# A change to a kernel

A Trainium2 kernel in Tile. Each change is traced through the code before it is run; then its result is given, and at the end why.

## The inputs

From the reference program:

~~~python
D_MODEL = 1024
BATCH = 1
SEQ = 1024
DEPTH = 2
CHUNK = 64
Q_BLOCK = 128
CONV_K = 4
EPS = 1e-6
GLA_HEADS = 4
GLA_DK = 64
GLA_DV = 128
GLA_QK = GLA_HEADS * GLA_DK
GLA_WIDTH = GLA_HEADS * GLA_DV
GLA_GATE_RANK = 16
GLA_GATE_TEMP = 16.0
DIFF_HEADS = 4
DIFF_DH = 64
DIFF_DV = 2 * DIFF_DH
DIFF_QK = DIFF_HEADS * 2 * DIFF_DH
DIFF_WIDTH = DIFF_HEADS * DIFF_DV
MIX_WIDTH = GLA_WIDTH + DIFF_WIDTH
GLA_CONV_WIDTH = 2 * GLA_QK + GLA_WIDTH
SPLIT_SIZES = (GLA_QK, GLA_QK, GLA_WIDTH, GLA_GATE_RANK, GLA_WIDTH,
               DIFF_QK, DIFF_QK, DIFF_WIDTH, DIFF_WIDTH)
IN_WIDTH = 2 * GLA_QK + 2 * GLA_WIDTH + GLA_GATE_RANK + 2 * DIFF_QK + 2 * DIFF_WIDTH
DEPTH_2 = 1
MLA_HEADS = 8
MLA_Q_LORA = 256
MLA_KV_LORA = 128
MLA_NOPE_DIM = 64
MLA_ROPE_DIM = 32
MLA_V_DIM = 64
ROPE_THETA = 10000.0
SC_DIM = 256
SC_WIDTH = 3
SSD_HEADS = 4
SSD_HEAD_DIM = 64
SSD_GROUPS = 2
SSD_STATE = 128
SSD_CONV_WIDTH = 4
SSD_CHUNK = 128
FFN_DIM = 2816
FFN_CONV_WIDTH = 3
NORM_EPS = 1e-6
def setup_inputs(seed=0):
    out = dict(first_inputs(seed))
    for name, value in second_inputs(seed + 1).items():
        if name != "x":
            out[name + "_2"] = value
    return out
def setup_inputs(seed=0):
    import zlib
    import numpy as np
    out = dict(_drawn_inputs(seed))
    spreads = {}
    factors = {'norm_g': 5.982,
     'b_gk': 8.0,
     'gla_norm_g': 8.0,
     'qn_g': 8.0,
     'kn_g': 8.0,
     'lam_q1': 5.635,
     'lam_k1': 4.347,
     'lam_q2': 4.485,
     'lam_k2': 5.793,
     'diff_norm_g': 8.0,
     'norm_mix_post_2': 28.408,
     'norm_ffn_pre_2': 20.184,
     'norm_ffn_post_2': 40.248,
     'mla_q_norm_2': 8.0,
     'mla_kv_norm_2': 8.0,
     'ssd_conv_b_2': 25.193,
     'ssd_d_2': 62.608,
     'ssd_norm_2': 37.64,
     'ffn_conv_b_2': 19.897,
     'ssd_dt_bias_2': 8.0,
     'ssd_a_log_2': 5.022}
    for name, (base, spread) in spreads.items():
        noise = np.random.default_rng([zlib.crc32(name.encode()), seed]).standard_normal(out[name].shape)
        drawn = base * np.exp(spread * noise) if base else spread * noise
        out[name] = __import__('jax').numpy.asarray(drawn.astype(out[name].dtype))
    for name, factor in factors.items():
        out[name] = (out[name] * factor).astype(out[name].dtype)
    return out
~~~

## The kernel

This version passes the check below. Parts that the changes do not touch are left out, as marked.

~~~python
import math
from contextlib import ExitStack
import numpy as np
import concourse.bass as bass
import concourse.tile as tile
from concourse import mybir
from concourse.masks import make_identity
F32 = mybir.dt.float32
F32R = mybir.dt.float32r
BF16 = mybir.dt.bfloat16
I32 = mybir.dt.int32
AF = mybir.ActivationFunctionType
ALU = mybir.AluOpType
AX = mybir.AxisListType
PSUM = bass.MemoryType.PSUM
DRAM = bass.MemoryType.DRAM
P = 128
D = 1024
S = 1024
KT = D // P
HALF = 512
NF = 22
WR = 2
EPS = 1e-6
NEG = -1.0e30
MAGIC = float(0x5F3759DF)
PI_SAFE = 3.1415925
def _vec_index():
    off, idx = 0, {}
    def put(name, n):
        nonlocal off
        idx[name] = off
        off += n
# ... lines 34 to 60 left out
VIDX, NVEC = _vec_index()
def build(ctx, tc, io, out, upto=99, dbg=None):
    nc = tc.nc
    V, A, T, G = nc.vector, nc.scalar, nc.tensor, nc.gpsimd
    const = ctx.enter_context(tc.tile_pool(name="const", bufs=1))
    wpool = ctx.enter_context(tc.tile_pool(name="wpool", bufs=2))
    small = ctx.enter_context(tc.tile_pool(name="small", bufs=4))
    dpool = ctx.enter_context(tc.tile_pool(name="dpool", bufs=1, space=DRAM))
    vec = const.tile([P, NVEC], F32, name="vec")
    nc.sync.dma_start(vec, io["vec"])
    def col(name, i=0, p0=0, p1=P):
        j = VIDX[name] + i
        return vec[p0:p1, j:j + 1]
    def col_block(name):
        return vec[:, VIDX[name]:VIDX[name] + KT]
    ident = const.tile([P, P], F32, name="ident")
    make_identity(nc, ident)
    ident_b = const.tile([P, P], BF16, name="ident_b")
    V.tensor_copy(ident_b, ident)
    ones_d = const.tile([P, P], F32, name="ones_d")
    G.memset(ones_d, 1.0 / D)
    ones_h = const.tile([P, P], F32, name="ones_h")
    G.memset(ones_h, 1.0 / 128)
    bones = const.tile([P, P], F32R, name="bones")
# ... lines 85 to 87 left out
    sel = const.tile([P, 4, P], F32, name="sel")
    for j in range(4):
        V.tensor_copy(sel[:, j, :].rearrange("p (g c) -> p g c", c=32), ident[:, 32 * j:32 * j + 32].unsqueeze(1).to_broadcast([P, 4, 32]))
    half = const.tile([P, P], BF16, name="half")
    G.memset(half, 0.0)
    G.memset(half[0:64, 64:128], NEG)
    tri = const.tile([P, P], BF16, name="tri")
    G.memset(tri, 0.0)
    G.affine_select(out=tri, in_=tri, compare_op=ALU.is_ge, fill=NEG, base=0, pattern=[[-1, P]], channel_multiplier=1)
    trit = const.tile([P, P], BF16, name="trit")
    G.memset(trit, 0.0)
    G.affine_select(out=trit, in_=trit, compare_op=ALU.is_ge, fill=NEG, base=0, pattern=[[1, P]], channel_multiplier=-1)
    def rows(shape=(P, S), dt=F32):
        return dpool.tile(list(shape), dt)
    def transpose(dst, src):
        n = src.shape[0]
        T.transpose(dst, src, ident[:n, :n])
    def load_w(src, kt, m=P, pool=None, tag="w", bufs=3, tiles=None):
        hi, lo = tiles or ((pool or wpool).tile([P, kt, m], F32R, tag=tag + e, name="w" + e, bufs=bufs) for e in "hl")
        n = kt * m
        fh, fl = (t.rearrange("p k m -> p (k m)") for t in (hi, lo))
        for a in range(0, n, HALF):
            b = min(n, a + HALF)
            raw = wpool.tile([P, HALF], F32, tag="wr", name="wr", bufs=WR)[:, :b - a]
            nc.sync.dma_start(raw, src[:, a:b])
            with tc.high_priority(offset=150):
                A.activation(fh[:, a:b], raw, AF.Copy)
                V.tensor_tensor(fl[:, a:b], raw, fh[:, a:b].bitcast(F32), ALU.subtract)
        return hi, lo
    def mm3(ps, w, r, start, stop):
        (wh, wl), (rh, rl) = w, r
        T.matmul(ps, wh, rh, start=start, stop=False)
        T.matmul(ps, wh, rl, start=False, stop=False)
        T.matmul(ps, wl, rh, start=False, stop=stop)
    def split(hi, lo, src):
        A.activation(hi, src, AF.Copy)
        V.tensor_tensor(lo, src, hi.bitcast(F32), ALU.subtract)
    def rstd_y(pss, dsts, y, eps=None):
        b = pss[0].shape[1] // 32
        n = b * len(pss)
        x, t = (small.tile([P, 64], F32, tag=f"nw{i}", name=f"nw{i}", bufs=2)[:, :n] for i in range(2))
        for i, (ps, d) in enumerate(zip(pss, dsts)):
# ... lines 130 to 136 left out
        for _ in range(3):
# ... lines 138 to 140 left out
    def spread(dst, y):
        V.transpose(out=dst, in_=y.unsqueeze(2).to_broadcast([P, y.shape[1], 32]))
    def rstd(pss, dsts, eps=None):
        b = pss[0].shape[1] // 32
        y = small.tile([P, 64], F32, tag="nw2", name="nw2", bufs=2)[:, :b * len(pss)]
        rstd_y(pss, dsts, y, eps)
        for i, d in enumerate(dsts):
            spread(d, y[:, i * b:(i + 1) * b])
    def softmax_rows(bank, dst, nk, passes, mask, sums):
        scs = []
        mx = small.tile([P, 2], F32, tag="mx", name="mx")
# ... lines 152 to 162 left out
        if len(scs) == 2:
            V.tensor_tensor(nb, nb, mx[:, 1:2], ALU.min)
        for i, (sc, n0, n1) in enumerate(scs):
            A.activation(dst[:, n0:n1], sc[:, :n1 - n0], AF.Exp, bias=nb, accum_out=sums[:, i:i + 1])
    def hsl(hf):
        return slice(hf * HALF, (hf + 1) * HALF)
    HT, hpool = [], []
    for hf in range(2):
        hpool.insert(0, ExitStack())
        hp = hpool[0].enter_context(tc.tile_pool(name=f"H{hf}", bufs=1, side="right"))
        HT.insert(0, [hp.tile([P, KT, HALF], F32R, name=f"H{e}{hf}") for e in "hl"])
    def hk(k, c0, c1):
        hf, o = divmod(c0, HALF)
        return tuple(t[:, k, o:o + c1 - c0] for t in HT[hf])
    def gemm_cols(ps, w, c0, c1, m=P):
        hi, lo = w
        for k in range(KT):
            mm3(ps, (hi[:, k, :m], lo[:, k, :m]), hk(k, c0, c1), k == 0, k == KT - 1)
# ... lines 181 to 183 left out
    def norm_split(t, xm, k, c0, c1, r, gcol, shift=None):
        V.scalar_tensor_tensor(t, xm, gcol(k), r, ALU.mult, ALU.mult)
        hi, lo = hk(k, c0, c1)
        if shift is None:
            split(hi, lo, t)
        else:
            A.activation(hi, t, AF.Identity, bias=shift(k))
            V.scalar_tensor_tensor(lo, t, shift(k), hi.bitcast(F32), ALU.add, ALU.subtract)
    mods = [[const.tile([P, KT], F32, name=f"mod{l}{p}") for p in range(3)] for l in range(2)]
    g1s = [const.tile([P, KT], F32, name=f"g1_{l}") for l in range(2)]
    PRE = (2, 4, 5)
    pre = {}
    pres = ExitStack()
    with ExitStack() as es:
        prep = pres.enter_context(tc.tile_pool(name="prep", bufs=1, space=PSUM, reuse_waits="tile"))
        pool = es.enter_context(tc.tile_pool(name="init", bufs=1))
        xt = [pool.tile([P, S], F32, name=f"x{k}") for k in range(KT)]
        crow = pool.tile([P, D], F32, name="crow")
        nc.sync.dma_start(crow, io["c"].to_broadcast([P, D]))
        for k in range(KT):
            nc.sync.dma_start(xt[k], io["xT"][k])
        t = pool.tile([P, S], F32, tag="sq0", name="sq0", bufs=2)
        A.activation(t, crow, AF.Tanh, scale=0.5)
        V.scalar_tensor_tensor(crow, t, 1.0, crow, ALU.add, ALU.mult)
        for j in PRE:
            pre[j] = [prep.tile([P, HALF], F32, name=f"pre{j}{hf}") for hf in range(2)]
        pss = pre[PRE[-1]]
        for k in range(KT):
            t = pool.tile([P, S], F32, tag="sq0", name="sq0", bufs=2)
            A.activation(t, xt[k], AF.Square)
            for hf in range(2):
                T.matmul(pss[hf], ones_d, t[:, hsl(hf)], start=k == 0, stop=k == KT - 1)
        rs = [pool.tile([P, HALF], F32, name=f"rs{hf}") for hf in range(2)]
# ... lines 217 to 219 left out
        for k in range(KT):
            acs = []
            for part in range(2):
                wt = pool.tile([P, D], F32, tag="adw", name="adw", bufs=4)
                nc.sync.dma_start(wt, io["w_ada0"][part, k])
                ac = small.tile([P, 1], F32, tag="ac", name="ac")
                V.scalar_tensor_tensor(wt, wt, 0.5, crow, ALU.mult, ALU.mult, accum_out=ac)
# ... lines 227 to 230 left out
            if k == 0:
                for j in PRE:
                    wi[j] = load_w(io["w_in"][0, j], KT, pool=pool, tag="wi", bufs=len(PRE))
            for hf in range(2):
                t = pool.tile([P, HALF], F32, tag="nt", name="nt", bufs=2)
                norm_split(t, xt[k][:, hsl(hf)], k, hf * HALF, (hf + 1) * HALF, rs[hf], lambda k: g1s[0][:, k:k + 1], lambda k: mods[0][0][:, k:k + 1])
            for j in PRE:
                for hf in range(2):
                    mm3(pre[j][hf], (wi[j][0][:, k, :], wi[j][1][:, k, :]), hk(k, hf * HALF, (hf + 1) * HALF), k == 0, k == KT - 1)
    od = dpool.tile([KT, P, S], F32, name="od")
    mixers, mixps = ExitStack(), ExitStack()
    L = mixers.enter_context(tc.tile_pool(name="L", bufs=1, reuse_waits="tile"))
    def wk(dt=F32, shape=(P, S)):
        return L.tile(list(shape), dt, tag="w", name="w", bufs=9)
    def sh(dt=F32, shape=(P, HALF)):
        return L.tile(list(shape), dt, tag="s", name="s", bufs=8)
    def big(tag, dt=F32, shape=(P, S)):
        return L.tile(list(shape), dt, tag=tag, name=tag, bufs={"w": 9, "p": 4, "ev": 2, "z": 2, "ah": 2, "al": 2}.get(tag, 1))
    def long():
        return big("al", F32, (P, HALF))
    preu = {}
    for j in PRE:
        preu[j] = wk()
        for hf in range(2):
            A.activation(preu[j][:, hsl(hf)], pre[j][hf], AF.Copy)
    pres.close()
    pm = mixps.enter_context(tc.tile_pool(name="pm", bufs=1, space=PSUM, reuse_waits="tile"))
    pc = mixps.enter_context(tc.tile_pool(name="pc", bufs=3, space=PSUM, reuse_waits="tile"))
    pt = mixps.enter_context(tc.tile_pool(name="pt", bufs=2, space=PSUM, reuse_waits="tile"))
    px = mixps.enter_context(tc.tile_pool(name="px", bufs=1, space=PSUM, reuse_waits="tile"))
    g.one_mm = False
    turns = {}
    def turn(name, n):
        turns[name] = (turns.get(name, -1) + 1) % n
        return turns[name]
    def mm_tile():
        return pm.tile([P, HALF], F32, tag="mb" if not g.one_mm and turn("mm", 2) else "ma", name="mm")
    def sc_tile():
        if g.one_mm and turn("sc", 4) == 3:
            return pm.tile([P, HALF], F32, tag="mb", name="sc")
        return pc.tile([P, HALF], F32, tag="sc", name="sc")
    def proj_steps(src, dst):
        w = load_w(src, KT)
        for hf in range(2):
            ps = mm_tile()
            gemm_cols(ps, w, hf * HALF, (hf + 1) * HALF)
            A.activation(dst[:, hsl(hf)], ps, AF.Copy)
            yield
    def proj(src, dst):
        for _ in proj_steps(src, dst):
            pass
    def tokens(dst, src, scale=1.0):
        for q in range(2):
            ps = pt.tile([P, 4, P], F32, tag="tp", name="tp")
            for i in range(4):
                transpose(ps[:, i, :], src[:, (4 * q + i) * P:(4 * q + i + 1) * P])
            A.activation(dst[:, 4 * q:4 * q + 4, :], ps, AF.Copy, scale=scale)
    def silu2(z):
        for hf in range(2):
            t, zh = sh(), z[:, hsl(hf)]
            A.activation(t, zh, AF.Tanh, scale=0.5)
            V.scalar_tensor_tensor(zh, t, 1.0, zh, ALU.add, ALU.mult)
    def token_cols(v, n):
        ps = px.tile([P, 4] + list(n), F32, tag="ax", name="tc")
        for j in range(4):
            T.matmul(ps[:, j], sel[:, j, :], v, start=True, stop=True)
        return ps
    def group_rstd(srcs, ones, c0=0, c1=S, eps=None, scale=1.0):
        pss, rs = [], []
        for src in srcs:
            for a in range(c0, c1, HALF):
                n = min(HALF, c1 - a)
                ps = pt.tile([P, HALF], F32, tag="tp", name="ms")[:, :n]
                for i, u in enumerate(src):
                    sq = sh()[:, :n]
                    A.activation(sq, u[:, a:a + n], AF.Square, scale=scale)
# ... lines 307 to 311 left out
                    G.tensor_tensor(lo, sq, hi.bitcast(F32), ALU.subtract)
                    T.matmul(ps, ones, hi, start=True, stop=False)
                    T.matmul(ps, ones, lo, start=False, stop=True)
                pss.append(ps)
        for src in srcs:
# ... lines 317 to 320 left out
    def headnorm(os_, ones, gcol, zs, dsts, c0=0, c1=S, direct=False, eps=None):
        if eps is not None:
            e = small.tile([P, 32], F32, tag="ec", name="ec", bufs=2)[:, :(c1 - c0) // 32]
# ... lines 324 to 326 left out
        for o, z, dst in zip(os_, zs, dsts):
            for a in range(c0, c1, HALF):
# ... lines 329 to 334 left out
                else:
                    nc.sync.dma_start(od[dst][:, a:b], r)
    def load_o(k, c0, c1):
        raw = sh()[:, :c1 - c0]
        nc.sync.dma_start(raw, od[k][:, c0:c1])
        split(*hk(k, c0, c1), raw)
    def sumsq(acc, src, first):
        if first:
            A.activation(acc, src, AF.Square)
        else:
            t = sh()[:, :acc.shape[1]]
            A.activation(t, src, AF.Square)
            V.tensor_tensor(acc, acc, t, ALU.add)
    def col_mean(acc):
        ps = px.tile([P, HALF], F32, tag="ax", name="nps")[:, :acc.shape[1]]
        T.matmul(ps, ones_d, acc, start=True, stop=True)
        return ps
    def slabs(tiles, n):
        return [t[:, a:a + n] for t in tiles for a in range(0, S, n)][:KT]
    cact2 = big("x4")
    nc.sync.dma_start(cact2, io["c"].to_broadcast([P, D]))
    silu2(cact2)
    later = [(0, 2, k) for k in range(KT)] + [(1, p, k) for p in range(3) for k in range(KT)]
    def ada_later(layer):
        if not later or layer == 0 and later[0][:2] == (1, 2):
            return
        l, part, k = later.pop(0)
        ac = small.tile([P, 2], F32, tag="ac2", name="ac")
        for i in range(2):
            wt = sh()
            nc.sync.dma_start(wt, io["w_ada1"][3 * l + part - 2, k, i])
            V.scalar_tensor_tensor(wt, wt, 0.5, cact2[:, hsl(i)], ALU.mult, ALU.mult, accum_out=ac[:, i:i + 1])
        b = VIDX[f"b_ada{l}"] + part * KT + k
        V.scalar_tensor_tensor(mods[l][part][:, k:k + 1], ac[:, 0:1], vec[:, b:b + 1], ac[:, 1:2], ALU.add, ALU.add)
    def layer(l, xsrc, xdst):
        lam_init = 0.8 - 0.6 * math.exp(-0.3 * l)
        win = io["w_in"][l]
        def conv_silu(j, ci):
            u = preu.pop(j, None) if l == 0 else None
            if u is None:
                u = big("p")
                proj(win[j], u)
            acc = wk()
            cw = lambda tap: col(f"conv{l}", tap * 8 + ci)
            A.activation(acc, u, AF.Copy, scale=cw(3))
            for s in (1, 2, 3):
# ... lines 381 to 386 left out
        lp = small.tile([64, 2], F32, tag="lp", name="lp", bufs=1)
        V.tensor_tensor(lp[:, 0:1], vec[0:64, lv:lv + 1], vec[0:64, lv + 1:lv + 2], ALU.mult)
        V.tensor_tensor(lp[:, 1:2], vec[0:64, lv + 2:lv + 3], vec[0:64, lv + 3:lv + 4], ALU.mult)
        lps = px.tile([P, 2], F32, tag="ax", name="ax")
        T.matmul(lps, ones_d[0:64], lp, start=True, stop=True)
        le = small.tile([P, 2], F32, tag="le", name="le", bufs=1)
        A.activation(le, lps, AF.Exp, scale=float(D))
        nlam = const.tile([P, 1], F32, name=f"nlam{l}")
        V.scalar_tensor_tensor(nlam, le[:, 1:2], -lam_init, le[:, 0:1], ALU.add, ALU.subtract)
        dg = const.tile([P, 1], F32, name=f"dg{l}")
        V.tensor_scalar(dg, col(f"diff_g{l}"), 0.5 * (1.0 - lam_init), None, ALU.mult)
        qg = const.tile([P, 1], F32, name=f"qg{l}")
        V.tensor_scalar(qg, col(f"qn{l}"), 0.125, None, ALU.mult)
        kg = col(f"kn{l}")
        gg = const.tile([P, 1], F32, name=f"gg{l}")
        V.tensor_scalar(gg, col(f"gla_g{l}"), 0.5, None, ALU.mult)
        graw = wpool.tile([P, KT, 16], F32, tag="wr", name="wr", bufs=WR)
        nc.sync.dma_start(graw, io["w_glr"][l].rearrange("p (k m) -> p k m", k=KT))
        gw = big("vl", F32R, (P, KT, 32))
        A.activation(gw[:, :, 0:16], graw, AF.Copy)
        V.tensor_tensor(gw[:, :, 16:32], graw, gw[:, :, 0:16].bitcast(F32), ALU.subtract)
        glr = big("vh", F32, (32, S))
        for hf in range(2):
            ps = mm_tile()
            for k in range(KT):
                for i, x in enumerate(hk(k, hf * HALF, (hf + 1) * HALF)):
                    T.matmul(ps[:32], gw[:, k, :], x, start=k == 0 and i == 0, stop=k == KT - 1 and i == 1)
            A.activation(glr[:, hsl(hf)], ps[:32], AF.Copy)
        wgk = long()[0:32, 0:256]
        nc.sync.dma_start(wgk, io["w_gk"][l])
        GQ, GK, GV, GZ, DQ, DK, DV, DZ = 0, 2, 4, 8, 12, 16, 20, 24
        def gla_pair(p):
            mn = wk()
            ab = wk()
            for hf in range(2):
                ps = px.tile([P, HALF], F32, tag="ax", name="ax")
# ... lines 423 to 434 left out
            a = L.tile([P, 16], F32, tag="ga", name="ga", bufs=2)
# ... lines 436 to 439 left out
            V.scalar_tensor_tensor(kc, kc, 0.5, mn, ALU.mult, ALU.mult)
            kt = wk(shape=(P, 8, P))
            tokens(kt, kc)
            vts = []
            for j in range(2):
                vc = conv_silu(GV + 2 * p + j, 4 + 2 * p + j)
                vt = wk(shape=(P, 8, P))
                tokens(vt, vc, 0.5)
                vts.append(vt)
            Ss = [wk(shape=(P, 8, P)), wk(shape=(P, 8, P))]
            prev = None
            for t in range(8):
                for c in range(2):
                    n = 2 * t + c
                    rs = slice(64 * c, 64 * c + 64)
                    ups = px.tile([P, 2, P], F32, tag="ax", name="ax")
                    for j in range(2):
                        T.matmul(ups[:, j, :], kt[rs, t, :], vts[j][rs, t, :], start=True, stop=True)
                    cur = Ss[n // 8][:, n % 8, :]
                    for j in range(2):
                        hs = slice(64 * j, 64 * j + 64)
                        if n == 0:
                            V.tensor_copy(cur[hs], ups[hs, j, :])
                        else:
                            V.scalar_tensor_tensor(cur[hs], prev[hs], a[hs, n:n + 1], ups[hs, j, :], ALU.mult, ALU.add)
                    prev = cur
            qc = conv_silu(GQ + p, p)
            os_ = [wk(), wk()]
            for qt in range(4):
                qb = big("ah", F32, (P, 4, 2, 64))
# ... lines 470 to 474 left out
                ops = px.tile([P, 4, 2, 64], F32, tag="ax", name="ax")
# ... lines 476 to 487 left out
        def diff_prep(h):
            res = Ns()
            res.eps = small.tile([P, 8], F32, tag="el", name="el", bufs=2)
# ... lines 491 to 493 left out
            proj(win[DQ + h], q)
            for i, r in enumerate(group_rstd([[k], [q]], bones)):
                u, c = ((k, kg), (q, qg))[i // 2]
                u = u[:, hsl(i % 2)]
                V.scalar_tensor_tensor(u, u, c, r, ALU.mult, ALU.mult)
            res.k, res.q = [], []
            for a, b in sl:
                t = wk(F32R)
                A.activation(t[a], k[a], AF.Copy)
                V.tensor_tensor(t[b], k[a], t[a].bitcast(F32), ALU.subtract)
                res.k.append(t)
            for hf in range(2):
                hi, lo = wk(F32R), wk(F32R)
                for m, (a, b) in enumerate(sl):
                    A.activation(hi[a, hsl(m)], q[a, hsl(hf)], AF.Copy)
                    nc.gpsimd.dma_start(hi[b, hsl(m)], hi[a, hsl(m)])
# ... lines 510 to 513 left out
            res.vl = big("vl", F32R, (P, 8, P))
            w = load_w(win[DV + h], KT)
            for hf in range(2):
                mm, v = mm_tile(), sh()
                gemm_cols(mm, w, hf * HALF, (hf + 1) * HALF)
                A.activation(v, mm, AF.Copy)
                ps = pt.tile([P, 4, P], F32, tag="tp", name="tp")
# ... lines 521 to 524 left out
        def diff_attn(r, o, sb):
            attn = []
            for i in (2 * sb, 2 * sb + 1):
                nk = (i + 1) * P
                ls = small.tile([P, 2, 2], F32, tag="ls", name="ls")
# ... lines 530 to 538 left out
                cf = small.tile([P, 1], F32, tag="cf", name="cf")
# ... lines 540 to 544 left out
            def mm(kb, c0, ah, al, start, stop):
                mm3(pv[:, c0:], (r.vh[:, kb, :], r.vl[:, kb, :]), (ah, al), start, stop)
# ... lines 547 to 549 left out
        def out_part(c0, c1, xs):
# ... lines 551 to 553 left out
            for m in range(KT):
                w = load_w(io["w_out"][l, m], KT)
                ps = mm_tile()[:, :n]
                gemm_cols(ps, w, c0, c1)
                A.activation(xs[m], ps, AF.Copy, scale=gate[:, m:m + 1])
            for m in range(KT):
                xo = big("ah", F32, (P, HALF))[:, :n]
                nc.sync.dma_start(xo, xsrc[m][:, c0:c1])
                V.tensor_tensor(xs[m], xs[m], xo, ALU.add)
                nc.sync.dma_start(xdst[m][:, c0:c1], xs[m])
                sumsq(acc, xs[m], m == 0)
            r = long()[:, :n]
            rstd([col_mean(acc)], [r])
            for k in range(KT):
                if l == 0:
                    norm_split(sh()[:, :n], xs[k], k, c0, c1, r, lambda k: g1s[1][:, k:k + 1], lambda k: mods[1][0][:, k:k + 1])
                else:
                    norm_split(sh()[:, :n], xs[k], k, c0, c1, r, lambda k: col("mix_pre", k))
        gla_pair(0)
        gla_pair(1)
        for h in range(4):
            r = diff_prep(h)
            o = wk()
            if h < 3:
                for sb in range(4):
# ... lines 579 to 589 left out
        def operand(c0, c1):
            for k in range(7):
                load_o(k, c0, c1)
            headnorm([o], ones_h, dg, [z], [7], c0, c1, True, r.eps)
# ... lines 594 to 596 left out
        operand(HALF, S)
        out_part(0, HALF, slabs([big("ev"), big("ev"), wk(), wk()], HALF))
        out_part(HALF, S, slabs([wk() for _ in range(4)], HALF))
    def pv_tile():
        if turn("pv", 2) == 0:
            g.pv = px.tile([P, HALF], F32, tag="ax", name="pv")
        i = turns["pv"]
        return g.pv[:, 256 * i:256 * i + 256]
    def weighted(attn, sb, mm):
        last = 2 * sb
        for k0 in range(0, last + 2, 2):
            ah = big("ah", F32R, (P, 4, P))
            al = big("al", F32R, (P, 4, P))
            tp = pt.tile([P, 4, P], F32, tag="tp", name="tp")
            bs = [(kb, e) for kb in range(2) for e in range(2) if k0 < last or e >= kb]
            for c, (kb, e) in enumerate(bs):
                transpose(tp[:, c, :], attn[e][:, (k0 + kb) * P:(k0 + kb + 1) * P])
            n = len(bs)
            split(ah[:, :n], al[:, :n], tp[:, :n])
            for kb in range(2):
                c0 = P if n == 3 and kb else 0
                h, lo = (t.rearrange("p c q -> p (c q)")[:, 256 * kb:256 * kb + 256 - c0] for t in (ah, al))
                mm(k0 + kb, c0, h, lo, k0 + kb == 0, k0 + kb == last + 1)
    xd = dpool.tile([KT, P, S], F32, name="xd0")
    xd1 = dpool.tile([KT, P, S], F32, name="xd1")
    xd2 = dpool.tile([KT, P, S], F32, name="xd2")
    yff = [const.tile([P, 16], F32, name=f"yff{i}") for i in range(2)]
    layer(0, io["xT"], xd)
    layer(1, xd, xd1)
    FIRST = (0, NF, 1, NF + 1)
    first = {}
    def mix():
        SSD, SC, CQ, CKV, KR = 0, 8, 14, 16, 17
        win = io["w_in2"]
        qd = dpool.tile([8, 96, S], F32, name="qd")
        kd = dpool.tile([8, 64, S], F32, name="kd")
        krd = dpool.tile([32, S], F32, name="krd")
        vd = dpool.tile([8, P, 8, 64], F32, name="vd")
# ... lines 635 to 637 left out
        c1 = float(np.float32(6.28125))
# ... lines 639 to 641 left out
        for hf in range(2):
            pi_, ang, kq = sh(I32), sh(), sh()
            nc.sync.dma_start(pi_, io["pos"][0:1, hsl(hf)].to_broadcast([P, HALF]))
            V.tensor_copy(ang, pi_)
            V.tensor_scalar(ang, ang, col("inv_freq"), None, ALU.mult)
# ... lines 647 to 655 left out
        def latent(j, n, ones, gain, scale):
            us = []
            for i in range(n):
                u = big("ev")
                proj(win[j + i], u)
                us.append(u)
            res = [(wk(F32R), wk(F32R)) for _ in us]
            for hf, r in enumerate(group_rstd([us], ones, scale=scale)):
                for i, u in enumerate(us):
                    uh = u[:, hsl(hf)]
                    V.scalar_tensor_tensor(uh, uh, gain[:, i:i + 1], r, ALU.mult, ALU.mult)
                    split(res[i][0][:, hsl(hf)], res[i][1][:, hsl(hf)], uh)
            return res
        def up(ps, w, k0, lat, hf):
            for k, (hi, lo) in enumerate(lat):
                mm3(ps, (w[0][:, k0 + k, :], w[1][:, k0 + k, :]), (hi[:, hsl(hf)], lo[:, hsl(hf)]), k == 0, k == len(lat) - 1)
        def up_tile():
            return sc_tile() if turn("up", 5) > 1 else mm_tile()
        def load_up(nm, tag):
            return load_w(io[nm], 8, tiles=[big(tag, F32R, (P, 8, P)) for _ in range(2)])
        qgain = small.tile([P, 2], F32, tag="qg", name="qg", bufs=1)
        V.tensor_scalar(qgain, vec[:, VIDX["q_norm"]:VIDX["q_norm"] + 2], 96.0 ** -0.5, None, ALU.mult)
# ... lines 678 to 682 left out
        for hf in range(2):
# ... lines 684 to 686 left out
            V.tensor_tensor(t[64:96], t[64:96], u[64:96], ALU.add)
            nc.sync.dma_start(krd[:, hsl(hf)], t[64:96])
        for t in range(8):
            ps, e = up_tile(), sh()
            a, b = (c[:, t * P:(t + 1) * P] for c in ckv[0])
            vh, vl = (w[:, 4:8, :].rearrange("p k m -> p (k m)") for w in wkv)
            T.matmul(ps, a, vh, start=True, stop=False)
            T.matmul(ps, a, vl, start=False, stop=False)
            T.matmul(ps, b, vh, start=False, stop=True)
            A.activation(e, ps, AF.Copy)
            nc.sync.dma_start(vd[:, :, t, :].rearrange("h p c -> p h c"), e.rearrange("p (h c) -> p h c", h=8))
        for w, lat, dst in ((wkv, ckv, kd), (wqn, cq, qd)):
            for p in range(4):
                for hf in range(2):
                    ps, t = up_tile(), sh()
                    up(ps, w, p * len(lat), lat, hf)
                    A.activation(t, ps, AF.Copy)
                    nc.sync.dma_start(dst[2 * p:2 * p + 2, 0:64, hsl(hf)], t)
        for quad in range(2):
            for hf in range(2):
# ... lines 707 to 711 left out
                V.tensor_tensor(t, t, u, ALU.add)
                nc.sync.dma_start(qd[4 * quad:4 * quad + 4, 64:96, hsl(hf)], t)
        dt, ab, u1 = (big("p", F32, (4, S)) for _ in range(3))
        dtb = col("dt_bias", 0, 0, 4)
# ... lines 716 to 723 left out
        ea = small.tile([4, 1], F32, tag="ea", name="ea", bufs=1)
# ... lines 725 to 735 left out
        pick = small.tile([P, 4], F32R, tag="pick", name="pick", bufs=1)
        V.tensor_tensor(pick, ident[:, 0:4], ident[:, 32:36], ALU.add)
        dps = pt.tile([P, 2, 8, 4], F32, tag="tp", name="dps")
# ... lines 739 to 741 left out
        dtc, nacs, aend, wend, dec = (L.tile([P, 8, 4], F32, name=f"dt{i}") for i in range(5))
        V.tensor_copy(dtc, dps[:, 0])
        V.tensor_scalar(nacs, dps[:, 1], -1.0, None, ALU.mult)
        def acs_rows(ps, h, hf, mask):
            T.matmul(ps, pick[:, h:h + 1].to_broadcast([P, P]), acs2[:, hsl(hf)], start=True, stop=not mask)
            if mask:
                T.matmul(ps, ident_b, trit.unsqueeze(1).to_broadcast([P, 4, P]), start=False, stop=True)
        def conv_silu(ci):
            u = big("ev")
            proj(win[SSD + 2 + ci], u)
            acc = wk()
            cw = lambda tap: col("ssd_conv", tap * 6 + ci)
            A.activation(acc, u, AF.Identity, scale=cw(3), bias=col("ssd_conv_b", ci))
            for s_ in (1, 2, 3):
# ... lines 756 to 765 left out
        for gi in range(2):
            xs = conv_silu(gi)
            Bm = conv_silu(2 + gi)
            Cm = conv_silu(4 + gi)
            xt_ = wk(shape=(P, 8, P))
            bt = wk(shape=(P, 8, P))
            tokens(xt_, xs)
            tokens(bt, Bm)
            dcs = []
            E = big("p")
            for j in range(2):
                h = 2 * gi + j
                dc = wk(shape=(P, 8, P))
                for hf in range(2):
                    ps = px.tile([P, 4, P], F32, tag="ax", name="ax")
                    acs_rows(ps, h, hf, False)
                    V.tensor_copy(aend[:, 4 * hf:4 * hf + 4, h], ps[:, :, P - 1])
                    js = slice(64 * j, 64 * j + 64)
                    A.activation(E[js, hsl(hf)], ps[js].rearrange("p c t -> p (c t)"), AF.Exp)
                    ps2 = px.tile([P, 4, P], F32, tag="ax", name="ax")
# ... lines 786 to 799 left out
            for c in range(7):
                st = px.tile([P, P], F32, tag="ax", name="ax")
# ... lines 802 to 809 left out
            for hf in range(2):
                yo = pt.tile([P, 4, P], F32, tag="tp", name="yo")
# ... lines 812 to 822 left out
                yd = pc.tile([P, 4, P], F32, tag="sc", name="yd")
                for c in range(4):
                    cc = 4 * hf + c
                    gp = px.tile([P, P], F32, tag="ax", name="ax")
# ... lines 827 to 837 left out
            ys.append(y)
        for hf, r in enumerate(group_rstd([ys], ones_d, scale=2.0)):
            for gi in range(2):
                yh = ys[gi][:, hsl(hf)]
                V.scalar_tensor_tensor(yh, yh, col("ssd_norm", gi), r, ALU.mult, ALU.mult)
                nc.sync.dma_start(od[6 + gi][:, hsl(hf)], yh)
        def short_conv(i):
            cg = big("ev")
# ... lines 846 to 850 left out
            yield from proj_steps(win[SC + i], bg)
            cw = lambda tap: col("sc_conv", tap * 2 + i)
            for hf in range(2):
                a, b = hf * HALF, (hf + 1) * HALF
# ... lines 855 to 859 left out
                V.tensor_tensor(t, t, bg[:, a:b], ALU.mult)
                nc.sync.dma_start(od[4 + i][:, a:b], t)
        def head(h):
            r = Ns()
            r.j = h % 2
            if r.j == 0:
                g.rl = small.tile([P, 2, 8, 2], F32, tag="rl", name="rl", bufs=2)
                G.memset(g.rl[:, :, 0:4, 1], 0.0)
            r.rl, r.ls = g.rl, g.rl[:, r.j]
            for nm in ("q", "k"):
                hi, lo = wk(F32R, (96, S)), wk(F32R, (96, S))
                for hf in range(2):
                    raw = sh(F32, (96, HALF))
                    if nm == "q":
                        nc.sync.dma_start(raw, qd[h][:, hsl(hf)])
                    else:
                        nc.sync.dma_start(raw[0:64], kd[h][:, hsl(hf)])
                        nc.sync.dma_start(raw[64:96], krd[:, hsl(hf)])
                    split(hi[:, hsl(hf)], lo[:, hsl(hf)], raw)
                setattr(r, nm, (hi, lo))
            r.v = big(("vh", "vl")[r.j], F32R, (P, 8, P))
            vr = sh(F32, (P, 8, 64))
            nc.sync.dma_start(vr, vd[h])
            split(r.v[:, :, 0:64], r.v[:, :, 64:128], vr)
            return r
        def mla(r, o, sb):
# ... lines 886 to 894 left out
            def mm(kb, c0, ah, al, start, stop):
                T.matmul(pv[:, c0:], r.v[:, kb, :], ah, start=start, stop=False)
                T.matmul(pv[:, c0:], r.v[:, kb, :], al, start=False, stop=stop)
            weighted(attn, sb, mm)
            t2 = sh(F32, (64, HALF))[:, :256]
            A.activation(t2, pv[64:128], AF.Copy)
            V.tensor_tensor(o[64 * r.j:64 * r.j + 64, sb * 256:(sb + 1) * 256], pv[0:64], t2, ALU.add)
        def scaled(o, rl, c0, c1):
            b0, n = c0 // P, (c1 - c0) // P
            l = small.tile([P, 2, 8], F32, tag="lc", name="lc", bufs=2)[:, :, :n]
# ... lines 905 to 907 left out
            y = small.tile([P, 32], F32, tag="yl", name="yl", bufs=2)[:, :4 * n]
            for j in range(2):
                hs = slice(64 * j, 64 * j + 64)
                V.tensor_copy(y[hs].rearrange("p (i j) -> p j i", j=4), ps[hs, :, j, :])
            for i, a in enumerate(range(c0, c1, HALF)):
                t = sh()
                spread(t, y[:, 16 * i:16 * i + 16])
                V.tensor_tensor(t, t, o[:, a:a + HALF], ALU.mult)
                yield a, t
        def out_part(c0, c1, xs, other):
            hf, n = c0 // HALF, HALF
            acc = long()
            for m in range(KT):
                w = load_w(io["w_out2"][m], KT)
                ps = mm_tile()
                gemm_cols(ps, w, c0, c1)
# ... lines 924 to 930 left out
            for m in range(KT):
                nc.sync.dma_start(xos[m], xd1[m][:, c0:c1])
            for m in range(KT):
                xo = xos[m]
                V.scalar_tensor_tensor(xs[m], xs[m], col("mix_post", m), r, ALU.mult, ALU.mult)
                V.tensor_tensor(xs[m], xs[m], xo, ALU.add)
                hi, lo = hk(m, c0, c1)
                A.activation(hi, xs[m], AF.Copy, scale=col("ffn_pre", m))
                V.scalar_tensor_tensor(lo, xs[m], col("ffn_pre", m), hi.bitcast(F32), ALU.mult, ALU.subtract)
                nc.sync.dma_start(xd2[m][:, c0:c1], xs[m])
                sumsq(acc, xs[m], m == 0)
            rstd_y([col_mean(acc)], [sh()], yff[hf])
        def operand(c0, c1, o):
            for k in (0, 1, 4, 5, 6, 7):
                load_o(k, c0, c1)
            split(*hk(3, c0, c1), next(scaled(o, r0.rl, c0, c1))[1])
        def take(steps, n=1):
            for _ in range(n):
                next(steps, None)
        g.one_mm = True
        heads = {0: head(0)}
        os_ = {}
        for pair in range(3):
            o = os_[pair] = big("z")
            for h in (2 * pair, 2 * pair + 1):
                heads[h + 1] = head(h + 1)
                if h in (2, 4):
                    for a, t in scaled(os_[pair - 1], heads[h - 2].rl, 0, S):
                        nc.sync.dma_start(od[pair - 1][:, a:a + HALF], t)
                for sb in range(4):
                    mla(heads[h], o, sb)
            if pair < 2:
                take(short_conv(pair), 99)
        r0, r1 = heads[6], head(7)
        for a, t in scaled(os_[2], heads[4].rl, 0, S):
            split(*hk(2, a, a + HALF), t)
        o = big("z")
        for r in (r0, r1):
            for sb in (0, 1):
                mla(r, o, sb)
        operand(0, HALF, o)
        g.one_mm = False
        for r in (r0, r1):
            for sb in (2, 3):
                mla(r, o, sb)
        operand(HALF, S, o)
        four = lambda: [big("ev"), big("ev"), big("p"), big("x4")]
        ws = lambda: [wk() for _ in range(4)]
        take(out_part(0, HALF, slabs(four(), HALF), ws), 99)
        for j, tags in zip(FIRST[2:], (("z", "z"), ("vh", "vl"))):
            first[j] = load_w(io["w_up"][j], KT, tiles=[big(t, F32R, (P, KT, P)) for t in tags])
        take(out_part(HALF, S, slabs(ws(), HALF), four), 99)
    mix()
    mixps.close()
    with ExitStack() as es:
        pm = es.enter_context(tc.tile_pool(name="Fpm", bufs=4, space=PSUM, reuse_waits="tile"))
        pd = es.enter_context(tc.tile_pool(name="Fpd", bufs=3, space=PSUM, reuse_waits="tile"))
        px = es.enter_context(tc.tile_pool(name="Fpx", bufs=1, space=PSUM, reuse_waits="tile"))
        u_tile = wk
        def cv_tile():
            return big("ev" if turn("cv", 3) else "x4")
        pre2 = {j: u_tile() for j in FIRST}
        ws = {j: first.get(j) or load_w(io["w_up"][j], KT) for j in FIRST}
        rff = wk()
        for hf in range(2):
            spread(rff[:, hsl(hf)], yff[hf])
        def up_half(w, u, hf):
            ps = pm.tile([P, HALF], F32, tag="mm", name="mm")
            gemm_cols(ps, w, hf * HALF, (hf + 1) * HALF)
            V.tensor_tensor(u[:, hsl(hf)], ps, rff[:, hsl(hf)], ALU.mult)
        def conv(j, u, c0, c1):
            acc = cv_tile()[:, :c1 - c0]
            cw = lambda tap: col("ffn_conv", tap * 2 * NF + j)
            A.activation(acc, u[:, c0:c1], AF.Identity, scale=cw(2), bias=col("ffn_conv_b", j))
            for s_ in (1, 2):
                o = s_ if c0 == 0 else 0
                V.scalar_tensor_tensor(acc[:, o:], u[:, c0 + o - s_:c1 - s_], cw(2 - s_), acc[:, o:], ALU.mult, ALU.add)
            return acc
        def g_tiles():
            tile_ = (lambda dt: big("z", dt)) if turn("g", 3) == 2 else wk
            return tile_(F32R), tile_(F32R)
        def gated(f, ug, uu, gh, gl, c0, c1):
            ga = conv(f, ug, c0, c1)
            ua = conv(NF + f, uu, c0, c1)
            A.activation(ga, ga, AF.Silu)
            V.tensor_tensor(ga, ga, ua, ALU.mult)
            split(gh[:, c0:c1], gl[:, c0:c1], ga)
        def load_d(f):
            return load_w(io["w_down"][f], 1, D, tiles=[big("p", F32R, (P, 1, D)) for _ in range(2)])
        ya = {}
        def yat(m, c0, c1):
            hf, o = divmod(c0, HALF)
            if (m, hf) not in ya:
                if m < 6:
                    ya[m, hf] = sh() if m < 4 else big(("ah", "al")[m - 4], F32, (P, HALF))
                else:
                    y = big(("vh", "vl")[m - 6])
                    ya[m, 0], ya[m, 1] = y[:, hsl(0)], y[:, hsl(1)]
            return ya[m, hf][:, o:o + c1 - c0]
        def down(gs, m, c0, c1, first):
            n = c1 - c0
            ps = pd.tile([P, HALF], F32, tag="dn", name="dn")[:, :n]
            for i, (gh, gl, w) in enumerate(gs):
                ms = slice(m * P, (m + 1) * P)
                mm3(ps, (w[0][:, 0, ms], w[1][:, 0, ms]), (gh[:, c0:c1], gl[:, c0:c1]), i == 0, i == 1)
            y = yat(m, c0, c1)
            if first:
                V.tensor_copy(y, ps)
            else:
                V.tensor_tensor(y, ps, y, ALU.add)
        for hf in range(2):
            for j in FIRST:
                up_half(ws[j], pre2[j], hf)
        def up_tile(j):
            u = pre2.pop(j, None)
            if u is None:
                w = load_w(io["w_up"][j], KT)
                u = u_tile()
                for hf in range(2):
                    up_half(w, u, hf)
            return u
        for f0 in range(0, NF - 2, 2):
            gs = []
            for f in (f0, f0 + 1):
                ug = up_tile(f)
                uu = up_tile(NF + f)
                gh, gl = g_tiles()
                gated(f, ug, uu, gh, gl, 0, S)
                gs.append((gh, gl))
            gs = [(gh, gl, load_d(f0 + i)) for i, (gh, gl) in enumerate(gs)]
            for m in range(KT):
                for hf in range(2):
                    down(gs, m, hf * HALF, (hf + 1) * HALF, f0 == 0)
        last = (NF - 2, NF - 1)
        us = {j: u_tile() for f in last for j in (f, NF + f)}
        gs = [g_tiles() for f in last]
        sqt = [t.bitcast(F32) for t in g_tiles()]
        xo = {}
        def ups(hf):
            for i, f in enumerate(last):
                for j in (f, NF + f):
                    up_half(load_w(io["w_up"][j], KT), us[j], hf)
                gated(f, us[f], us[NF + f], gs[i][0], gs[i][1], hf * HALF, (hf + 1) * HALF)
        def downs(c0, c1, on_pe):
            n = c1 - c0
            ps = px.tile([P, HALF], F32, tag="ax", name="nps")[:, :n]
            if not on_pe:
                acc = cv_tile()[:, :n]
            for m in range(KT):
                down(gs, m, c0, c1, False)
                y = yat(m, c0, c1)
                t = sqt[m % 2][:, hsl(m // 2 % 2)][:, :n]
                A.activation(acc if m == 0 and not on_pe else t, y, AF.Square)
                if on_pe:
                    T.matmul(ps, ones_d, t, start=m == 0, stop=m == KT - 1)
                elif m:
                    V.tensor_tensor(acc, acc, t, ALU.add)
            if not on_pe:
                T.matmul(ps, ones_d, acc, start=True, stop=True)
            return ps
        def scale_of(ps):
            r = cv_tile()[:, :ps.shape[1]]
            rstd([ps], [r])
            return r
        def finish(c0, c1, r):
            for m in range(KT):
                y = yat(m, c0, c1)
                V.scalar_tensor_tensor(y, y, col("ffn_post", m), r, ALU.mult, ALU.mult)
                V.tensor_tensor(y, y, xo[m, c0 // HALF][:, c0 % HALF:c0 % HALF + c1 - c0], ALU.add)
                nc.sync.dma_start(out[m][:, c0:c1], y)
        ups(0)
        gs = [gs[i] + (load_d(f),) for i, f in enumerate(last)]
        hpool[0].close()
        xp = es.enter_context(tc.tile_pool(name="X", bufs=1, side="right", reuse_waits="tile"))
        for h in range(2):
            xt = xp.tile([P, KT, HALF], F32, name=f"xo{h}")
            for m in range(KT):
                xo[m, h] = xt[:, m, :]
                nc.sync.dma_start(xo[m, h], xd2[m][:, hsl(h)])
        ups(1)
        ps = downs(0, HALF, False)
        r1 = scale_of(ps)
        ps = downs(HALF, HALF + 256, True)
        r2 = scale_of(ps)
        ps3 = downs(HALF + 256, S, True)
        finish(0, HALF, r1)
        finish(HALF, HALF + 256, r2)
        finish(HALF + 256, S, scale_of(ps3))
    hpool[1].close()
    mixers.close()
    if dbg is not None:
        src = {1: xd, 2: xd1, 25: xd2}.get(upto, od)
        for k in range(KT):
            nc.sync.dma_start(dbg[k], src[k])
def _cols(w, cols, kt):
    m = w[:, cols]
    return np.ascontiguousarray(m.reshape(kt, P, -1).transpose(1, 0, 2).reshape(P, -1))
def _chan(v):
    return np.asarray(v).reshape(-1, P).T
def _rep(v):
    v = np.asarray(v).reshape(-1)
    return np.tile(v, P // v.size)[:, None]
def _pad(v, p0=0):
    r = np.zeros((P, 1), np.float32)
    v = np.asarray(v).reshape(-1)
    r[p0:p0 + v.size, 0] = v
    return r
def layout(inputs):
    i = {k: np.asarray(v) for k, v in inputs.items()}
    a = {}
    vec = np.zeros((P, NVEC), np.float32)
    def put(name, arr):
        vec[:, VIDX[name]:VIDX[name] + arr.shape[1]] = arr
    put("c", _chan(i["c"]))
    for l in range(2):
        put(f"norm_g{l}", _chan(i["norm_g"][l]))
        put(f"b_ada{l}", _chan(i["b_ada"][l]))
        put(f"conv{l}", np.concatenate([_chan(i["conv_w"][l, t]) for t in range(4)], 1))
        put(f"b_gk{l}", _chan(i["b_gk"][l]))
        put(f"qn{l}", _rep(i["qn_g"][l]))
        put(f"kn{l}", _rep(i["kn_g"][l]))
        put(f"gla_g{l}", _chan(i["gla_norm_g"][l]))
        put(f"diff_g{l}", _chan(i["diff_norm_g"][l]))
        put(f"lam{l}", np.concatenate([_pad(i[n][l]) for n in ("lam_q1", "lam_k1", "lam_q2", "lam_k2")], 1))
    for nm in ("mix_pre", "mix_post", "ffn_pre", "ffn_post"):
        put(nm, _chan(i[f"norm_{nm}_2"][0]))
    a["xT"] = np.ascontiguousarray(i["x"][0].T).reshape(KT, P, S)
    ada = i["w_ada"].reshape(2, D, 3, KT, P).transpose(0, 2, 3, 4, 1).reshape(6, KT, P, D)
    a["w_ada0"] = ada[:2]
    a["w_ada1"] = ada[2:].reshape(4, KT, P, 2, HALF).transpose(0, 1, 3, 2, 4)
    a["c"] = i["c"]
# ... lines 1162 to 1185 left out
    a["w_out2"] = np.stack([_cols(i["w_out_2"][0], np.arange(c, c + P), KT) for c in range(0, D, P)])
    a["w_up"] = np.stack([_cols(i["ffn_w_up_2"][0], np.arange(c, c + P), KT) for c in range(0, 2 * NF * P, P)])
    a["w_down"] = i["ffn_w_down_2"][0].reshape(NF, P, D)
    a["pos"] = i["positions_2"]
    put("q_norm", _chan(i["mla_q_norm_2"][0]))
# ... lines 1191 to 1205 left out
def kernel(**inputs):
    import concourse.bacc as bacc
    from concourse.bass_utils import run_bass_kernel_spmd
    arrays = {f"in_{k}_dram": v for k, v in layout(inputs).items()}
    nc = bacc.Bacc("TRN2", target_bir_lowering=False, num_devices=1)
    io = {k[3:-5]: nc.dram_tensor(k, v.shape, mybir.dt.from_np(v.dtype), kind="ExternalInput").ap() for k, v in arrays.items()}
    out = nc.dram_tensor("out_0_dram", (KT, P, S), F32, kind="ExternalOutput").ap()
    with tile.TileContext(nc) as tc, ExitStack() as ctx:
        build(ctx, tc, io, out)
    r = run_bass_kernel_spmd(nc, [arrays], core_ids=[0])
    return np.ascontiguousarray(np.asarray(r.results[0]["out_0_dram"]).reshape(D, S).T).reshape(1, S, D)
~~~

## The check

Each version is built for the chip and then run in the instruction-level simulator with its race detector on. The run must end, and the outputs must be finite and agree with the reference within bounds. A version can fail by a data race, a semaphore race, a deadlock, NaN or inf, wrong values, a read of memory that it has not written, or a refusal by the build. The simulator fills memory that was never written with NaN and refuses most reads of bytes that still belong to an earlier tile. Tile gives a tile its slot at its first write; tiles of one tag take their slots in the order in which the code first writes them, while other ready work may be reordered; a deadlock over slots is found when the kernel is built.

## Change 1, to the kernel above

~~~diff
--- before.py
+++ after.py
@@ -1049,27 +1049,33 @@
                 for hf in range(2):
                     up_half(w, u, hf)
             return u
-        for f0 in range(0, NF - 2, 2):
+        def pair_down(gs, f0, hfs):
+            for hf in hfs:
+                for m in range(KT):
+                    down(gs, m, hf * HALF, (hf + 1) * HALF, f0 == 0)
+        def pair(f0, tiles):
             gs = []
             for f in (f0, f0 + 1):
                 ug = up_tile(f)
                 uu = up_tile(NF + f)
-                gh, gl = g_tiles()
+                gh, gl = tiles()
                 gated(f, ug, uu, gh, gl, 0, S)
                 gs.append((gh, gl))
-            gs = [(gh, gl, load_d(f0 + i)) for i, (gh, gl) in enumerate(gs)]
-            for m in range(KT):
-                for hf in range(2):
-                    down(gs, m, hf * HALF, (hf + 1) * HALF, f0 == 0)
+            return [(gh, gl, load_d(f0 + i)) for i, (gh, gl) in enumerate(gs)]
+        for f0 in range(0, NF - 4, 2):
+            pair_down(pair(f0, g_tiles), f0, range(2))
+        ahead = iter([[wk(F32R), wk(F32R)], [big("z", F32R), big("z", F32R)]])
+        before = pair(NF - 4, lambda: next(ahead))
         last = (NF - 2, NF - 1)
         us = {j: u_tile() for f in last for j in (f, NF + f)}
-        gs = [g_tiles() for f in last]
-        sqt = [t.bitcast(F32) for t in g_tiles()]
+        sqt = [u_tile() for _ in range(2)]
         xo = {}
         def ups(hf):
-            for i, f in enumerate(last):
+            for f in last:
                 for j in (f, NF + f):
                     up_half(load_w(io["w_up"][j], KT), us[j], hf)
+        def gates(hf):
+            for i, f in enumerate(last):
                 gated(f, us[f], us[NF + f], gs[i][0], gs[i][1], hf * HALF, (hf + 1) * HALF)
         def downs(c0, c1, on_pe):
             n = c1 - c0
@@ -1099,21 +1105,30 @@
                 V.tensor_tensor(y, y, xo[m, c0 // HALF][:, c0 % HALF:c0 % HALF + c1 - c0], ALU.add)
                 nc.sync.dma_start(out[m][:, c0:c1], y)
         ups(0)
-        gs = [gs[i] + (load_d(f),) for i, f in enumerate(last)]
         hpool[0].close()
         xp = es.enter_context(tc.tile_pool(name="X", bufs=1, side="right", reuse_waits="tile"))
-        for h in range(2):
-            xt = xp.tile([P, KT, HALF], F32, name=f"xo{h}")
-            for m in range(KT):
-                xo[m, h] = xt[:, m, :]
-                nc.sync.dma_start(xo[m, h], xd2[m][:, hsl(h)])
-        ups(1)
+        gs = [[xp.tile([P, S], F32R, name=f"g{e}{i}") for e in "hl"] for i in range(2)]
+        gates(0)
+        gs = [(*gs[i], load_d(f)) for i, f in enumerate(last)]
+        xt = xp.tile([P, KT, HALF], F32, name="xo0")
+        for m in range(KT):
+            xo[m, 0] = xt[:, m, :]
+            nc.sync.dma_start(xo[m, 0], xd2[m][:, hsl(0)])
+        pair_down(before, NF - 4, (0,))
         ps = downs(0, HALF, False)
         r1 = scale_of(ps)
+        finish(0, HALF, r1)
+        ups(1)
+        gates(1)
+        for m in range(0, KT, 2):
+            t = u_tile()
+            for i in range(2):
+                xo[m + i, 1] = t[:, hsl(i)]
+                nc.sync.dma_start(xo[m + i, 1], xd2[m + i][:, hsl(1)])
+        pair_down(before, NF - 4, (1,))
         ps = downs(HALF, HALF + 256, True)
         r2 = scale_of(ps)
         ps3 = downs(HALF + 256, S, True)
-        finish(0, HALF, r1)
         finish(HALF, HALF + 256, r2)
         finish(HALF + 256, S, scale_of(ps3))
     hpool[1].close()
~~~

### Trace

1. The diff, in order.
 - Main loop: the body becomes `pair(f0, tiles)` and `pair_down(gs, f0, hfs)`. The range shrinks to `NF - 4`, and `down` now iterates halves outside and `m` inside. Tags touched include "w", "z", "p", "dn", "s", "ah", "al", "vh", "vl".
 - `ahead` / `before`: pair 18, 19 is computed with explicit tiles (two "w", two "z"), and its `down` calls are deferred.
 - `sqt`: two "w" tiles replace bitcast `g_tiles`. `gs` for the last pair is no longer built here.
 - `ups` loses its `gated` call, which moves to `gates(hf)`.
 - Tail: the last pair's `g` tiles come from pool "X" (four [P, S]). `load_d` for 20 and 21 comes after `gates(0)`. `xo0` stays in "X", and the second half of `xo` goes into four "w" tiles.
 - Tail order: `pair_down(before, …, (0,))`, `downs(0, HALF)`, `finish(0)`, `ups(1)`, `gates(1)`, `pair_down(before, …, (1,))`, then the two `downs` on quarter widths.

2. Loop reorder. Does the first trip still create every `y` before it is added to? With f0 = 0, `first` is true for all 16 (m, hf) pairs, so `V.tensor_copy(y, ps)` writes each slice. `yat(6, 0, 512)` makes "vh" and fills `ya[6, 0]` and `ya[6, 1]`; the later hf = 1 trip writes the second half itself. Eight `sh()` tiles fill the "s" ring of 8, and two "ah" plus two "al" fit their 2. At f0 = 16 all are adds. This closes on the `if first:` line.

3. The `g_tiles` turns. Nine pairs give 18 calls, numbered 0 to 17. Call 16 has turn 1 and gives "w"; call 17 has turn 2 and gives "z". Can `ahead`'s "z" pair, first written in `gated(19, …)`, get the two "z" slots? The older pair is last read by `pair_down(…, 16, range(2))`, which is coded earlier and depends on nothing later. It closes there.

4. The "w" ring holds 9. At `downs(0, HALF)` the live tiles are gh and gl of f = 18 (2), `rff` (1), `us` (4) and `sqt` (2), which is 9 exactly. The `ug`/`uu` tiles of pair 18 die in their `gated`. Do the four `t = u_tile()` for `xo` fit afterwards? `us` is last read in `gates(1)` and `rff` in `ups(1)`, both coded before those DMAs, so five slots are free for four tiles. The ring has no spare but is not exceeded.

5. Pool "X" on the right. `hpool[0].close()` frees two [P, KT, HALF] tiles of 8 × 512 × 4 = 16,384 bytes, so 32,768. The new content is 4 × 4,096 + 16,384 = 32,768 bytes, the same as the two former `xo` tiles. The closed half is `HT[0]`, used through `hk` for columns 0 to 511; `ups(0)` reads it before the close, and `ups(1)` uses `HT[1]`. No growth.

6. `gates(1)` calls `conv` with c0 = 512, so `o = 0` and the read is `u[:, 512 - s_:1024 - s_]`. Columns 510 and 511 were written by `ups(0)` and 512 on by `ups(1)`. `gated` writes halves of the "X" tiles, and `downs(0, HALF)` reads only columns 0 to 511, which `gates(0)` wrote. The `sqt` slices are written by `A.activation(…, AF.Square)` before the matmul or add that reads them. All are F32 in SBUF, legal for the engines used.

7. The "p" ring, whose `bufs` entry is `"p": 4`. `load_d` is `tiles=[big("p", F32R, (P, 1, D)) for _ in range(2)]`, so each call takes two slots. `pair` for f0 = 18 ends in `return [(gh, gl, load_d(f0 + i)) …]`: load_d(18) and load_d(19) take all four slots.
 Who reads them last? `down` runs `mm3(ps, (w[0][:, 0, ms], w[1][:, 0, ms]), …)` with `w` from `before`. Both `pair_down(before, NF - 4, (0,))` and `pair_down(before, NF - 4, (1,))` walk m = 0…7, so every one of the four tiles is read again in the second call. None is released before it.

8. Between those, `gs = [(*gs[i], load_d(f)) for i, f in enumerate(last)]` asks for load_d(20) and load_d(21): four more "p" tiles. Their first write is `A.activation(fh[:, a:b], raw, AF.Copy)` inside `load_w`. That write must wait for a release, and the release follows `pair_down(before, …, (1,))`. In the former code the pair's `down` calls all came ahead of the next `load_d`, so four slots sufficed; here eight are wanted at once.

9. Could the scheduler save this by running `pair_down(before, …, (1,))` early, while load_d(20) waits? Its operands, the `before` gates over 0 to S, are ready. But each `down` makes `pd.tile([P, HALF], F32, tag="dn", …)`, a ring of 3. Tiles of one tag are first written in code order. The "dn" sequence is eight for `before` half 0, then eight for `downs(0, HALF, False)`, and only later eight for `before` half 1.
 The first "dn" of `downs(0, …)` is written at i = 0 by `mm3` with `w` = load_d(20), whose tiles have no slot. So the half-1 "dn" tiles cannot be first written before that one.

10. The cycle: load_d(20) first write → needs a "p" slot → needs the half-1 `pair_down(before)` matmuls → their "dn" tiles come after those of `downs(0, …)` → those matmuls read load_d(20). No timing opens it, since every edge is a slot count, a tag order or a data dependence. Freeing "dn" banks does not help, because the ring is blocked by order, not by occupancy.

11. Does anything else release "p" earlier? Other "p" users, such as `conv_silu`, the dt work, `E` and `four()`, are all in the mixers and finished long before. Pairs 0 to 17 release theirs in their own `pair_down`. Nothing shortens the life of load_d(18) and load_d(19).

12. Remaining places. `finish(0, HALF, r1)` now precedes `ups(1)`: `r1` is a "cv" tile read there and released before `gates(1)` cycles "ev" and "x4". The single "ax" bank is freed by `scale_of` before the next `downs`. `mm3` with the "X" gate tiles uses F32R on both sides. None of these fails by itself.

13. Weighing: space, "w", "z", indices and first writes close. The "p" ring is asked for eight live tiles with four slots, and the "dn" order forbids the only escape. A deadlock over slots is found at build, before anything runs, so the forecast is a deadlock at the `load_d` for 20 and 21.

Verdict before the run: it deadlocks (chance of passing: 3 in 100).

### Result

The version deadlocked.

~~~text
DeadlockException: Deadlock detected!
Tile wr_21247 (needed by I-21248, InstDMACopy from kernel.py::112) is waiting for a slot of tag 'wr' (without tag= or offset=, a tile's tag is its name) of pool 'wpool' (bufs=2); all of that tag's slots are held by wr_21237, wr_21241.
Tile p_21235 (needed by I-21239, InstActivation from kernel.py::114) is waiting for a slot of tag 'p' (without tag= or offset=, a tile's tag is its name) of pool 'L' (bufs=4); all of that tag's slots are held by p_21033, p_21034, p_21043, p_21044.
If the tiles on a line above must be live at the same time, raise bufs= for their tag or give some of them another tag.
  line 1228, in kernel: with tile.TileContext(nc) as tc, ExitStack() as ctx:
~~~

## Trying a fix

Steps 7 to 10 found this: p_21235 is the first tile of load_d(20), and p_21033, p_21034, p_21043, p_21044 are the weights of 18 and 19. The wr line follows from the blocked split. Two of three "wh"/"wl" slots can hold the last pair.

~~~diff
--- before.py
+++ after.py
@@ -1110,5 +1110,5 @@
         gs = [[xp.tile([P, S], F32R, name=f"g{e}{i}") for e in "hl"] for i in range(2)]
         gates(0)
-        gs = [(*gs[i], load_d(f)) for i, f in enumerate(last)]
+        gs = [(*gs[i], load_w(io["w_down"][f], 1, D)) for i, f in enumerate(last)]
         xt = xp.tile([P, KT, HALF], F32, name="xo0")
         for m in range(KT):
~~~

The default tiles of load_w are 4,096 bytes per partition for either shape, so no space is added and "p" keeps its four tiles. The down weights hold two slots of each tag to the end; ups(1) must pass its four loads through the third, each released by its own up_half. The "w" ring at nine and the reuse in pool "X" close on recount. A hidden ordering fault is the remaining risk, judged small. Chance of passing: 88 in 100.

The patched version passed the check.

The pass confirms that other slots for the last pair's down weights remove the deadlock, and that no second fault was hidden in this check; the patched version was not run on a chip. The patch cures the fault and keeps the deferral. It gives up prefetch room: while `ups(1)` runs, one of three "wh" and "wl" slots each is left. Raising "p" to 8 would need 16,384 more bytes per partition, whose room is not shown.

## Why change 1 failed

A slot is free for a new tile only after the last use of the tile that holds it. Tiles of one tag are also first written in code order, so a free slot does not let a later tile overtake. The first part is what the message reports, and the second is the check's stated rule. Before the change, every `down` of 18 and 19 stood ahead of the `load_d` of 20, so their release waited for nothing coded later.

On a chip. The build stops while the instructions are being ordered, so no program exists and nothing reaches a chip.

The trace in hindsight. Steps 7 to 10 decided it, and the passing run bears them out: with the "p" demand down to four tiles, the build finds an order.

Step 8 is false in two details. "Between those" is wrong: the `gs` line is coded ahead of both `pair_down(before, …)` calls. "Their first write is `A.activation(fh[:, a:b], raw, AF.Copy)`" holds only for the two hi tiles of the four; the two lo tiles are first written by `V.tensor_tensor(fl[:, a:b], …)`. The cycle is unchanged.

The trace left out the "wr" ring of `WR = 2`, the first line of the message, which is a consequence of the stalled activation. The build of the failing version stopped before steps 4, 5, 6 and 12 could be tested in full. The patched version leaves the "w" tiles, pool "X", the indices and the order of the tail as they were, and it passed, which agrees with those steps.

To carry over. When a change defers any of a stage's reads past the next stage's loads, count the slots of the deferred operands' tag together with the new loads. If they exceed `bufs`, check whether anything, such as the output tag's first-write order, keeps the deferred reads behind work that needs those loads.
